# A change to a kernel

A Trainium2 kernel in raw Bass. Each change is traced through the code before it is run; then its result is given, and at the end why.

## The inputs

From the reference program:

~~~python
D_MODEL = 1024
BATCH = 1
SEQ = 256
DEPTH = 1
CHUNK = 64
D_MIX = D_MODEL
D_CONV = D_MIX // 2
CONV_K = 3
D_SSM = D_MIX - D_CONV
SSM_HEADDIM = 64
SSM_HEADS = D_SSM // SSM_HEADDIM
SSM_GROUPS = 2
SSM_STATE = 128
SSM_CONV_K = 4
D_XBC = D_SSM + 2 * SSM_GROUPS * SSM_STATE
D_IN_PROJ = 3 * D_CONV + D_SSM + D_XBC + SSM_HEADS
N_EXPERTS = 64
TOP_K = 8
N_EXPERT_GROUPS = 8
TOPK_GROUPS = 4
D_EXPERT = 256
D_SHARED = 256
ROUTED_SCALE = 2.5
EPS = 1e-6
kernel_name = "hybrid_conv_ssd_moe_adaln_block"
_drawn_inputs = setup_inputs
def setup_inputs(seed: int = 0) -> dict:
    key = jax.random.key(seed)
    ks = iter(jax.random.split(key, 32))
    L = DEPTH
    def nrm(shape, scale):
        return jax.random.normal(next(ks), shape, jnp.float32) * scale
    x = nrm((BATCH, SEQ, D_MODEL), 1.0)
    c = nrm((BATCH, D_MODEL), 1.0)
    w_ada = nrm((L, D_MODEL, 6 * D_MODEL), 0.5 * D_MODEL ** -0.5)
    b_ada = nrm((L, 6 * D_MODEL), 0.02)
    norm_mix_g = 1.0 + nrm((L, D_MODEL), 0.02)
    w_in = nrm((L, D_MODEL, D_IN_PROJ), D_MODEL ** -0.5)
    conv_a_w = nrm((L, CONV_K, D_CONV), CONV_K ** -0.5)
    ssm_conv_w = nrm((L, SSM_CONV_K, D_XBC), SSM_CONV_K ** -0.5)
    ssm_conv_b = nrm((L, D_XBC), 0.02)
    dt0 = jnp.exp(jax.random.uniform(next(ks), (L, SSM_HEADS), jnp.float32, math.log(1e-3), math.log(1e-1)))
    ssm_dt_bias = dt0 + jnp.log(-jnp.expm1(-dt0))
    ssm_a_log = jnp.log(jax.random.uniform(next(ks), (L, SSM_HEADS), jnp.float32, 1.0, 16.0))
    ssm_d = 1.0 + nrm((L, SSM_HEADS), 0.1)
    ssm_norm_g = 1.0 + nrm((L, D_SSM), 0.02)
    w_out = nrm((L, D_MIX, D_MODEL), D_MIX ** -0.5)
    norm_ffn_g = 1.0 + nrm((L, D_MODEL), 0.02)
    w_router = nrm((L, D_MODEL, N_EXPERTS), D_MODEL ** -0.5)
    router_bias = nrm((L, N_EXPERTS), 0.01)
    we_gate = nrm((L, N_EXPERTS, D_MODEL, D_EXPERT), D_MODEL ** -0.5)
    we_up = nrm((L, N_EXPERTS, D_MODEL, D_EXPERT), D_MODEL ** -0.5)
    we_down = nrm((L, N_EXPERTS, D_EXPERT, D_MODEL), D_EXPERT ** -0.5)
    ws_gate = nrm((L, D_MODEL, D_SHARED), D_MODEL ** -0.5)
    ws_up = nrm((L, D_MODEL, D_SHARED), D_MODEL ** -0.5)
    ws_down = nrm((L, D_SHARED, D_MODEL), D_SHARED ** -0.5)
    norm_final_g = 1.0 + nrm((D_MODEL,), 0.02)
    return {"x": x, "c": c, "w_ada": w_ada, "b_ada": b_ada, "norm_mix_g": norm_mix_g,
            "w_in": w_in, "conv_a_w": conv_a_w, "ssm_conv_w": ssm_conv_w, "ssm_conv_b": ssm_conv_b,
            "ssm_dt_bias": ssm_dt_bias, "ssm_a_log": ssm_a_log, "ssm_d": ssm_d, "ssm_norm_g": ssm_norm_g,
            "w_out": w_out, "norm_ffn_g": norm_ffn_g, "w_router": w_router, "router_bias": router_bias,
            "we_gate": we_gate, "we_up": we_up, "we_down": we_down,
            "ws_gate": ws_gate, "ws_up": ws_up, "ws_down": ws_down, "norm_final_g": norm_final_g}
def setup_inputs(seed=0):
    import zlib
    import numpy as np
    out = dict(_drawn_inputs(seed))
    spreads = {}
    factors = {}
    for name, (base, spread) in spreads.items():
        noise = np.random.default_rng([zlib.crc32(name.encode()), seed]).standard_normal(out[name].shape)
        drawn = base * np.exp(spread * noise) if base else spread * noise
        out[name] = __import__('jax').numpy.asarray(drawn.astype(out[name].dtype))
    for name, factor in factors.items():
        out[name] = (out[name] * factor).astype(out[name].dtype)
    return out
~~~

## The kernel

This version passes the check below. Parts that the changes do not touch are left out, as marked.

~~~python
from contextlib import ExitStack
import concourse.bass as bass
from concourse import mybir
# ... lines 4 to 10 stand in the diff
AX = mybir.AxisListType
D = 1024
KD = D // P
TT = 2
TOK = TT * P
# ... lines 16 to 26 left out
NE = 64
# ... lines 28 to 31 left out
FT = FE // P
# ... lines 33 to 57 left out
UNIT_OF = [i for i, unit in enumerate(UNITS) for _ in unit]
FIRST_POS = [UNIT_OF.index(i) for i in range(len(UNITS))]
# ... lines 60 to 71 left out
ROWS_OF = [ROWS[KIND[p]][EXPERTS[p].index(q)] for q, p in enumerate(POS_OF)]
# ... lines 73 to 83 left out
A, I, O, S = "ada", "in", "out", "shared"
LOADS = [(A, 0, 0), (A, 1, 1), (A, 2, 2), (I, 3, 3), (I, 2, 0), (A, 3, 1), (A, 4, 2), (I, 1, 1), (A, 5, 2),
         (I, 0, 3), (A, 6, 2), (O, 0, 0), (O, 1, 1), (A, 7, 2), (S, 0, 3), (A, 8, 2)]
ADA_COLS = 2 * D
# ... lines 88 to 101 left out
def build(nc, x, c, w_ada, b_ada, norm_mix_g, w_in, conv_a_w, ssm_conv_w, ssm_conv_b, ssm_dt_bias,
          ssm_a_log, ssm_d, ssm_norm_g, w_out, norm_ffn_g, w_router, router_bias, we_gate, we_up,
          we_down, ws_gate, ws_up, ws_down, norm_final_g, out):
    with ExitStack() as ctx:
        def sb(name, shape, dt=F32):
            return ctx.enter_context(nc.sbuf_tensor(name, shape, dt))
        def sem(name):
            return ctx.enter_context(nc.semaphore(name))
        ring = sb("ring", [P, NSLOT - 1, SLOTW])
        X = sb("X", [P, TT, D])
        hT_at = nc.sbuf_base
        hT = sb("hT", [P, KD, TOK])
        MOD = sb("MOD", [P, 6 * D])
        gffn_at = nc.sbuf_base
        gffn = sb("gffn", [P, D])
        gfin = sb("gfin", [P, D])
        arena_at = nc.sbuf_base
        arena = sb("arena", [P, 13352])
# ... lines 120 to 126 left out
        tokrow = arena[:, 13352 - TOK:13352]
# ... lines 128 to 159 left out
        PS = ctx.enter_context(nc.psum_tensor("PS", [P, 8, 512], F32))
        o = [0]
        def part(n):
            o[0] += n
            return arena[:, o[0] - n:o[0]]
        XPf = part(XB * 260)
        XP = XPf.rearrange("p (b n) -> p b n", b=XB)
        CU = XPf[:, 0:CBLK * TOK].rearrange("p (b n) -> p b n", b=CBLK)
        CB = XPf[:, CBLK * TOK:2 * CBLK * TOK].rearrange("p (b n) -> p b n", b=CBLK)
        XC = part(XB * TOK).rearrange("p (b n) -> p b n", b=XB)
        SZ = part(CBLK * TOK).rearrange("p (b n) -> p b n", b=CBLK)
        CC = part(CBLK * 258).rearrange("p (b n) -> p b n", b=CBLK)
        DTX = part(TT * DS).rearrange("p (t n) -> p t n", t=TT)
        prm = DTX[0:R_END, 0, 0:P]
        Ef = part(3 * NH * P)
        E = Ef.rearrange("p (h v n) -> p v h n", v=3, h=NH)
        YC = part(KD * TOK).rearrange("p (b n) -> p b n", b=KD)
        CBT = part(3 * NG * P).rearrange("p (v g n) -> p v g n", v=3, g=NG)
        XN = YC.rearrange("p b n -> p (b n)").rearrange("p (t n) -> p t n", t=TT)
        T1 = Ef[:, 0:2 * D].rearrange("p (t n) -> p t n", t=TT)
        SQ = Ef[:, 0:CBLK * TOK].rearrange("p (b n) -> p b n", b=CBLK)
        RSB = Ef[:, CBLK * TOK:CBLK * TOK + 2 * TOK].rearrange("p (b n) -> p b n", b=2)
        AB = MOD[:, 0:TT * NH * P].rearrange("p (t h n) -> p t h n", t=TT, h=NH)
# ... lines 183 to 189 stand in the diff
        HTT = part(2 * FE).rearrange("p (b n) -> p b n", b=2)
        y_at = arena_at + 4 * o[0]
        o[0] += 2 * D
# ... lines 193 to 208 stand in the diff
        W64 = TT * NE
        score = part(W64).rearrange("p (t e) -> p t e", t=TT)
        sel = part(W64).rearrange("p (t e) -> p t e", t=TT)
        msel = part(W64).rearrange("p (t e) -> p t e", t=TT)
        maskf = part(W64).rearrange("p (t e) -> p t e", t=TT)
        gates = part(W64).rearrange("p (t e) -> p t e", t=TT)
        top8 = part(TT * NGR * 8).rearrange("p (t g j) -> p t g j", t=TT, g=NGR)
        gs = part(TT * NGR).rearrange("p (t g) -> p t g", t=TT)
        grank = part(TT * NGR).rearrange("p (t g) -> p t g", t=TT)
        g8 = part(TT * NGR).rearrange("p (t g) -> p t g", t=TT)
        m8 = part(TT * 8).rearrange("p (t j) -> p t j", t=TT)
        maskb = part(W64 // 2).bitcast(BF16).rearrange("p (t e) -> p t e", t=TT)
        cmp = part(NE)
        capb = XTf[:, 2 * D:2 * D + P]
# ... lines 223 to 283 left out
        ya_ready = sem("ya_ready")
# ... lines 285 to 292 stand in the diff
        score_ready = sem("score_ready")
# ... lines 294 to 320 left out
        hid_ready = sem("hid_ready")
# ... lines 322 to 329 stand in the diff
        more_cap_ps = sem("more_cap_ps")
# ... lines 331 to 338 left out
        more_hid = sem("more_hid")
# ... lines 340 to 347 stand in the diff
        fin_ms = sem("fin_ms")
# ... lines 349 to 355 left out
        def bank(b):
            return PS[:, b, :]
# ... lines 358 to 366 left out
        def down_w(s):
            return slot_mem(s)[:, GU:GU + FT * D].rearrange("p (c n) -> p c n", c=FT)
        def gu_cols(w, k, c=None):
            cols = w[:, :, k, :].rearrange("p a (n c) -> p a c n", c=FT)
            return cols if c is None else cols[:, :, c, :]
        def parts_before(p):
            return sum(2 if kind in (WIDE, MIXED) else 1 for kind in KIND[:p])
# ... lines 374 to 383 left out
        def gather_steps(p):
            i, place = UNIT_OF[p], p - FIRST_POS[UNIT_OF[p]]
            steps = max(1, len(UNITS[i]) - 1)
            if i + 1 == len(UNITS) or place >= steps:
                return [], []
            n = KD // 2 // steps
            pairs = list(range(place * n, place * n + n))
            return pairs[:n // 2], pairs[n // 2:]
        def xt_bank(n):
            return 4 + n % 2 if n < 4 else 4
# ... lines 394 to 397 left out
        def halves(p):
            return 2 if KIND[p] in (WIDE, MIXED) else 1
        def y_part(y, p, h):
            c0 = 512 * (halves(p) - 1 - h)
            return y[:, c0:c0 + 512]
        @block.sync
        def _(sp):
# ... lines 405 to 412 left out
            for n, (what, j, s) in enumerate(LOADS):
# ... lines 414 to 434 left out
                elif what == O:
                    user[s] = (mix_ps, 2 * TT)
                    k0, k1 = OUT_K[j]
                    sp.dma_start(ring[:, s, 0:(k1 - k0) * D].rearrange("p (k n) -> p k n", n=D),
# ... lines 439 to 453 left out
            for q in range(FIXED, NE):
# ... lines 455 to 458 left out
                elif s == NSLOT - 1:
                    sp.wait_ge(h2_ready, TT)
# ... lines 461 to 466 left out
                if before is not None:
                    if q - 1 >= NSLOT:
                        sp.wait_ge(down_ps, parts_before(POS_OF[PROC[q - 1 - NSLOT]] + 1))
# ... lines 470 to 473 left out
            sp.wait_ge(down_ps, parts_before(POS_OF[PROC[NE - 1 - NSLOT]] + 1))
# ... lines 475 to 490 left out
        def _(pool):
# ... lines 492 to 499 left out
            pool.memset(MOD[:, 2 * D:6 * D], 0.0).then_inc(mod_zero, 1)
# ... lines 501 to 511 left out
            link(pool.iota(tokid[:], pattern=[[P, TT]], base=-TOK, channel_multiplier=1,
# ... lines 513 to 521 left out
            link(pool.iota(tokrow, pattern=[[1, TOK]], base=0, channel_multiplier=0,
# ... lines 523 to 531 left out
            link(pool.memset(capcol[0:1, :], float(ROWS_OF[0])))
            link(pool.iota(idcol[:], pattern=[[0, 1]], base=1, channel_multiplier=1,
# ... lines 534 to 546 stand in the diff
                               pattern=[[0, 2], [1000, 2], [1, 32]], base=-1000 * sub,
                               channel_multiplier=0, allow_small_or_imprecise_dtypes=True))
# ... lines 549 to 555 left out
            for i in range(len(UNITS)):
                if i:
                    pool.wait_ge(slot_ps, i)
                for u, q in enumerate(of_unit(i)):
# ... lines 560 to 563 left out
                for u, q in enumerate(of_unit(i)):
# ... lines 565 to 567 left out
        def _(act):
# ... lines 569 to 578 left out
            act.dma_start(prm[R_BA:R_END, :], b_ada[0, 0:2 * D].rearrange("(b q) -> b q", q=P)).then_inc(params_in, 16)
# ... lines 580 to 594 left out
            act.copy(COL[:], PS[:, 7, 0:R_END]).then_inc(col_ready, 1)
            act.wait_ge(xnT_ps, 1)
            for b in range(4):
                act.copy(hT[:, 2 * b:2 * b + 2, :].rearrange("p k n -> p (k n)"), bank(2 + b)).then_inc(xnT_ready, 1)
            act.wait_ge(mod_zero, 1)
            act.dma_start(MOD[0:1, 2 * D:6 * D], b_ada[0:1, 2 * D:6 * D]).then_inc(bada_in, 16)
# ... lines 601 to 605 left out
            for half in range(2):
                act.dma_start(dskip[HD * half:HD * half + HD, :],
                              ssm_d[0].rearrange("(b q) -> q b", q=2)[half].partition_broadcast(HD),
# ... lines 609 to 626 left out
            for q, m in enumerate(ORDER):
# ... lines 628 to 630 left out
                src = PS[:, 2 + q % QB, 0:TOK]
                if m >= 16:
                    act.copy(XP[:, m - 16, SK - 1:SK - 1 + TOK], src).then_inc(proj_evac, 1)
                elif m >= 12:
                    act.activation(SZ[:, m - 12, :], src, ACT.Silu).then_inc(proj_evac, 1)
                elif m >= 8:
                    act.copy(CU[:, m - 8, :], src).then_inc(proj_evac, 1)
                elif m >= 4:
                    act.copy(CC[:, m - 4, CK - 1:CK - 1 + TOK], src).then_inc(proj_evac, 1)
                else:
                    act.copy(CB[:, m, :], src).then_inc(proj_evac, 1)
# ... lines 642 to 651 left out
            def copy_mod_rows(rows):
                for r in rows:
                    act.wait_ge(modrow_ps, r + 1)
# ... lines 655 to 663 stand in the diff
            for t in range(TT):
# ... lines 665 to 671 left out
                act.wait_ge(h2_ready, t + 1)
                act.wait_ge(h2T_ps, t + 1)
# ... lines 674 to 685 stand in the diff
                act.copy(HTT[:, t, :], PS[:, 5, 0:FE]).then_inc(shT_ready, 1)
# ... lines 687 to 689 left out
            def copy_xT(i, pairs):
                for j in pairs:
                    if j % 2 == 0:
                        _, w = unit_cols(i)
                        act.wait_ge(xT_ps, 4 * i + j + 1)
                        act.copy(XT[:, i % 2, 2 * j:2 * j + 2, 0:w],
                                 bank(xt_bank(4 * i + j)).rearrange("p (k n) -> p k n", k=2)[:, :, 0:w]).then_inc(xT_act, 1)
            def silu_gate(p):
                w = FE // 2 * halves(p)
# ... lines 699 to 702 left out
            def copy_hidT(p):
# ... lines 704 to 712 stand in the diff
            for p in range(NPOS):
                if p + 1 < NPOS:
                    silu_gate(p + 1)
                else:
# ... lines 717 to 727 stand in the diff
                    with act.Fori(0, NE) as e:
                        for half in range(2):
                            act.wait_ge(more_xT_ps, e * 2 + (2 * NE * r + half + 1))
                            act.copy(XTf[:, 512 * half:512 * half + 512], bank(4)).then_inc(more_xT, 1)
                        act.wait_ge(more_gu, e + (NE * r + 1))
                        act.activation(SG[:, 0, :], PS[:, 6, 0:FE], ACT.Silu).then_inc(more_sg, 1)
                        act.wait_ge(more_hidT_ps, e + (NE * r + 1))
# ... lines 735 to 741 stand in the diff
                act.wait_ge(fin_ss, t + 1)
# ... lines 743 to 746 left out
        def _(dve):
# ... lines 748 to 766 left out
            link(dve.tensor_scalar(small[:, 2:4], small[:, 0:2], 1.0 / D, EPS, ALU.mult, ALU.add), ms_ready)
# ... lines 768 to 770 left out
            dve.tensor_copy(mod1, bank(1)).then_inc(mod1_ready, 1)
# ... lines 772 to 786 left out
            dve.tensor_copy(dtrow, PS[:, 1, 0:TOK]).then_inc(dtrow_ready, 1)
# ... lines 788 to 813 left out
            evac = {m: q + 1 for q, m in enumerate(ORDER)}
            def conv(b):
                dve.wait_ge(proj_evac, evac[16 + b])
                w = [COL[:, R_CS + k * XB + b:R_CS + k * XB + b + 1] for k in range(SK)]
                link(dve.tensor_scalar(XC[:, b, :], XP[:, b, 0:TOK], w[0], None, ALU.mult))
                for k in range(1, SK):
                    link(dve.scalar_tensor_tensor(out=XC[:, b, :], in0=XP[:, b, k:k + TOK], scalar=w[k],
                                                  in1=XC[:, b, :], op0=ALU.mult, op1=ALU.add),
                         conv_ready if k == SK - 1 else None)
            def gated_conv(b):
                dve.wait_ge(proj_evac, max(evac[4 + b], evac[8 + b], evac[b]))
                cc = CC[:, b, CK - 1:CK - 1 + TOK]
                link(dve.tensor_tensor(cc, cc, CU[:, b, :], ALU.mult))
                w = [COL[:, R_CA + k * CBLK + b:R_CA + k * CBLK + b + 1] for k in range(CK)]
                link(dve.tensor_scalar(YC[:, b, :], CC[:, b, 0:TOK], w[0], None, ALU.mult))
                for k in range(1, CK):
                    link(dve.scalar_tensor_tensor(out=YC[:, b, :], in0=CC[:, b, k:k + TOK], scalar=w[k],
# ... lines 831 to 843 left out
            link(dve.tensor_tensor(csv[:, 3 * NH:4 * NH], csv[:, 2 * NH:3 * NH], csv[:, 0:NH], ALU.subtract), cs_ready)
# ... lines 845 to 848 left out
            for t in range(TT):
                signal(dve.tensor_tensor(DTX[:, t, :].rearrange("p (h n) -> p h n", h=NH),
                                         bank(t).rearrange("p (h n) -> p h n", h=NH),
                                         dt_[:, t * NH:(t + 1) * NH].unsqueeze(2).to_broadcast([P, NH, HD]),
                                         ALU.mult), dtx_ready)
            for t in range(TT):
                dve.wait_ge(csrow_ps, t + 1)
                for v in ([0] if t == 0 else [2, 1]):
                    for h in range(NH):
                        src = PS[:, h // 4, (h % 4) * P:(h % 4) * P + P]
                        if v != 1:
                            ins = dve.tensor_scalar(E[:, v, h, :], src, csv[:, t * NH + h:t * NH + h + 1], 0.0,
                                                    ALU.subtract, ALU.min)
# ... lines 862 to 911 left out
            for t in range(TT):
                for h in range(2):
                    r = 2 * t + h
                    cols = slice(512 * h, 512 * h + 512)
                    dve.wait_ge(mix_ps, r + 1)
                    link(dve.tensor_tensor(T1[:, t, cols], bank(2 + r), MOD[:, 2 * D + 512 * h:2 * D + 512 * h + 512],
                                           ALU.mult))
                    link(dve.tensor_tensor(X[:, t, cols], X[:, t, cols], T1[:, t, cols], ALU.add), x2_ready)
                if t == 0:
                    dve.wait_ge(gains_in, 16 * 3)
                    dve.wait_ge(modrow_ready, 6)
                    link(dve.scalar_tensor_tensor(out=MOD[:, 4 * D:5 * D], in0=MOD[:, 4 * D:5 * D], scalar=1.0, in1=gffn[:],
                                                  op0=ALU.add, op1=ALU.mult))
                link(dve.tensor_tensor(T1[:, t, :], X[:, t, :], MOD[:, 4 * D:5 * D], ALU.mult))
                dve.wait_ge(ss_ready, TT + t + 1)
                link(dve.tensor_scalar(small[:, 2 + t:3 + t], small[:, t:t + 1], 1.0 / D, EPS, ALU.mult, ALU.add),
# ... lines 928 to 930 left out
                link(dve.scalar_tensor_tensor(out=H2P[:, t, :], in0=T1[:, t, :], scalar=small[:, 8 + t:9 + t],
                                              in1=MOD[:, 3 * D:4 * D], op0=ALU.mult, op1=ALU.add), h2_ready)
# ... lines 933 to 961 left out
            def gather_matrix(i):
                where, _ = unit_cols(i)
                dve.wait_ge(cur_copied, staged(i))
                for u, q in enumerate(of_unit(i)):
                    c0, c1 = where[q]
                    for t in range(TT):
                        dve.tensor_scalar(G[:, i % 2, t, c0:c1], slots[:, 0:c1 - c0], rank_col(q, u, t), None,
                                          ALU.is_equal).then_inc(gmat_ready, 1)
            def one_hots(i):
# ... lines 971 to 973 left out
                for u, q in enumerate(of_unit(i)):
# ... lines 975 to 981 left out
            def decode(i):
                dve.wait_ge(slot_ps, i + 1)
                n = len(UNITS[i])
                cols = slice(FIRST_POS[i], FIRST_POS[i] + n)
                ps = PS[:, 7, SLOT_COL:SLOT_COL + n * NCOL].rearrange("p (e c) -> p e c", e=n)
                dve.tensor_scalar(tokf[:, cols], ps[:, :, 0], float(TOK), None, ALU.add).then_inc(slot_ready, 1)
                dve.tensor_reduce(gate[:, cols], ps[:, :, 1:4], AX.X, ALU.add).then_inc(slot_ready, 1)
# ... lines 989 to 1008 left out
            def overflow_flag():
                ncol, kcol, rank, more, cap = (keycol[0:NE, i:i + 1] for i in range(5))
                dve.wait_ge(ranks_read, 1)
                for n, rows in enumerate((96, 64, 32)):
# ... lines 1013 to 1019 left out
            def copy_xT(i, pairs):
                for j in pairs:
                    if j % 2 == 1:
                        _, w = unit_cols(i)
                        dve.wait_ge(xT_ps, 4 * i + j + 1)
                        dve.tensor_copy(XT[:, i % 2, 2 * j:2 * j + 2, 0:w],
                                        bank(xt_bank(4 * i + j)).rearrange("p (k n) -> p k n", k=2)[:, :, 0:w]
                                        ).then_inc(xT_dve, 1)
            def hidden(p):
                w = FE // 2 * halves(p)
                dve.wait_ge(sg_ready, p + 1)
                dve.scalar_tensor_tensor(out=HID[:, p % 2, 0:w], in0=SG[:, p % 2, 0:w], scalar=gate[:, p:p + 1],
                                         in1=PS[:, 6, w:2 * w], op0=ALU.mult, op1=ALU.mult).then_inc(hid_ready, 1)
# ... lines 1033 to 1042 stand in the diff
            overflow_flag()
            link(dve.tensor_tensor(gates, score, maskf, ALU.mult))
# ... lines 1045 to 1049 left out
            for part_no in range(3):
                rt = RT[:, :, :, 1 + part_no]
                link(dve.tensor_copy(rt, gates), rt_ready)
                if part_no < 2:
                    link(dve.tensor_tensor(gates, gates, rt, ALU.subtract))
# ... lines 1055 to 1062 left out
            for p in range(NPOS):
                i, place = UNIT_OF[p], p - FIRST_POS[UNIT_OF[p]]
                if place == 0:
# ... lines 1066 to 1070 left out
                if place == 0 and i + 1 < len(UNITS):
                    decode(i + 1)
                for part_no, pairs in enumerate(gather_steps(p)):
                    copy_xT(i + 1, pairs)
                    if part_no == 0:
                        scatter_matrix(p)
# ... lines 1077 to 1084 stand in the diff
                dve.tensor_copy(capb[0:NE, :], keycol[0:NE, 4:5].to_broadcast([NE, P])).then_inc(more_cap, 1)
                dve.wait_ge(more_cap_ps, 1)
                for t in range(TT):
                    dve.tensor_tensor(rankm[:, t, :], rankm[:, t, :], PS[:, 7, 0:NE], ALU.subtract).then_inc(more_cap, 1)
                dve.wait_ge(more_cap, 1 + TT)
                dve.memset(small[:, 13:14], 0.0).then_inc(more_done, 1)
                for r in range(2):
# ... lines 1092 to 1094 left out
                    with dve.Fori(0, NE) as e:
                        for t in range(TT):
                            dve.tensor_scalar(onehot[:, t, 0, :], slots[:], rankm[:, t, bass.ds(e, 1)], None,
                                              ALU.is_equal).then_inc(more_onehot, 1)
                            dve.tensor_scalar(G[:, 0, t, 0:P], slots[:], rankm[:, t, bass.ds(e, 1)], None,
# ... lines 1100 to 1102 left out
                        dve.tensor_scalar(tokf[:, 0:1], PS[:, 7, 0:1], float(TOK), None, ALU.add).then_inc(more_slot, 1)
                        dve.tensor_reduce(gate[:, 0:1], PS[:, 7, 1:4], AX.X, ALU.add).then_inc(more_slot, 1)
                        dve.wait_ge(more_slot, e * 2 + (2 * NE * r + 2))
                        dve.tensor_scalar(SCAT[:, 0, :], tokrow, tokf[:, 0:1], None,
                                          ALU.is_equal).then_inc(more_scat, 1)
                        dve.wait_ge(more_sg, e + (NE * r + 1))
# ... lines 1109 to 1119 stand in the diff
            dve.wait_ge(summed, NPOS)
            dve.wait_ge(modrow_ready, 8)
            for t in range(TT):
                link(dve.tensor_tensor(SH[:, t, :].rearrange("p (a n) -> p a n", a=2), PS[:, 2 * t:2 * t + 2, :],
                                       MOD[:, 5 * D:6 * D].rearrange("p (a n) -> p a n", a=2), ALU.mult))
                link(dve.tensor_tensor(X[:, t, :], X[:, t, :], SH[:, t, :], ALU.add), fin_ss)
            for t in range(TT):
                dve.wait_ge(ss_ready, 2 * TT + t + 1)
                link(dve.tensor_scalar(small[:, 2 + t:3 + t], small[:, t:t + 1], 1.0 / D, EPS, ALU.mult, ALU.add),
# ... lines 1129 to 1134 left out
        def _(pe):
# ... lines 1136 to 1138 left out
            def ada_rows(part_no):
                n = load_no(A, part_no)
                k0, k1 = ADA_K[part_no]
# ... lines 1142 to 1151 left out
            for k in range(KD):
                for t in range(TT):
                    m = pe.transpose(PS[:, 2 + k // 2, (k % 2) * TOK + t * P:(k % 2) * TOK + t * P + P],
# ... lines 1155 to 1165 left out
            def dt_rows():
                for k in range(KD):
                    g = k % 4
                    m = pe.matmul(PS[32 * g:32 * g + 32, 1, 0:TOK], w3[:, k, LASTP - 32:LASTP], hT[:, k, :],
# ... lines 1170 to 1177 left out
            def project(q):
# ... lines 1179 to 1186 left out
                for k in range(KD):
                    if q == 0:
                        pe.wait_ge(h1_odd if k % 2 else h1_ready, k // 2 + 1)
                    mm = pe.matmul(PS[:, 2 + q % QB, 0:TOK], w[:, k, (m % 6) * P:(m % 6) * P + P], hT[:, k, :],
# ... lines 1191 to 1204 left out
            def cs_rows(t):
# ... lines 1206 to 1209 left out
                for half in range(2):
                    m = pe.matmul(bank(half), ones[:], AB[:, t, 4 * half:4 * half + 4, :], start=True, stop=True)
# ... lines 1212 to 1219 left out
            def y_heads():
                pe.wait_ge(wts_ready, 3 * NG)
                for h in range(NH):
                    b, r = h // 2, (h % 2) * HD
                    c0 = (b % 2) * TOK
                    lhs = [DTX[:, t, h * HD:(h + 1) * HD] for t in range(TT)]
                    pe.matmul(PS[r:r + HD, b // 2, c0:c0 + TOK], lhs[0], E[:, 0:2, h, :], start=True, stop=False)
                    m = pe.matmul(PS[r:r + HD, b // 2, c0 + P:c0 + TOK], lhs[1], E[:, 2, h, :], start=False, stop=True)
                m.then_inc(y_ps, 1)
            def y_squares():
                pe.wait_ge(sq_ready, 1)
                for b in range(CBLK):
                    m = pe.matmul(PS[:, 7, 0:TOK], ones[:], SQ[:, b, :], start=(b == 0), stop=(b == CBLK - 1))
# ... lines 1233 to 1253 left out
            def mod_rows(r):
                c0 = 2 * D + 512 * r
# ... lines 1256 to 1258 left out
                pe.matmul(bank(r % 2), ones[:], MOD[:, c0:c0 + 512], start=True, stop=True).then_inc(modrow_ps, 1)
# ... lines 1260 to 1262 left out
            def h2_transposes(t):
                pe.wait_ge(x2_ready, 2 * t + 2)
                pe.wait_ge(h2_ready, t + 1)
                for k in range(KD):
                    m = pe.transpose(PS[:, 2 + 2 * t + k // 4, (k % 4) * P:(k % 4) * P + P],
                                     H2P[:, t, k:D:KD], ident[:])
# ... lines 1269 to 1280 left out
            for t in range(TT):
                for h in range(2):
                    for place, k in enumerate(OUT_ORDER):
                        j = 0 if k < OUT_K[0][1] else 1
                        n = load_no(O, j)
                        if t == 0 and h == 0 and k < CBLK:
                            pe.wait_ge(ya_ready, place - CBLK + 1)
                        w = ring[:, slot_of(n), 0:6 * D].rearrange("p (k n) -> p k n", n=D)
                        m = pe.matmul(bank(2 + 2 * t + h), YC[:, k, t * P:(t + 1) * P],
                                      w[:, k - OUT_K[j][0], 512 * h:512 * h + 512],
                                      start=(place == 0), stop=(place == KD - 1))
# ... lines 1292 to 1296 left out
            def shared_gate_up(t, ks):
                for k in ks:
                    m = pe.matmul(bank(6 - 2 * t).rearrange("p (a c n) -> p a c n", a=2, c=FT), hT[:, k, t * P:(t + 1) * P],
                                  gu_cols(gu_w(slot_of(ns)), k), start=(k == 0), stop=(k == KD - 1))
                if ks[-1] == KD - 1:
                    m.then_inc(sgu_ps, 1)
# ... lines 1303 to 1309 left out
            def shared_down(t):
                pe.wait_ge(shT_ready, t + 1)
                w = down_w(slot_of(ns))
                for h in range(2):
                    for cc in range(FT):
                        m = pe.matmul(bank(2 * t + h), HTT[:, t, cc * P:(cc + 1) * P], w[:, cc, 512 * h:512 * h + 512],
                                      start=(cc == 0), stop=(cc == FT - 1))
                m.then_inc(sy_ps, 1)
            def slot_values(i):
# ... lines 1319 to 1323 left out
                for place in range(len(UNITS[i])):
                    qs = EXPERTS[FIRST_POS[i] + place]
                    for q in qs:
                        u = us.index(q)
                        for t in range(TT):
                            m = pe.matmul(PS[:, 7, SLOT_COL + place * NCOL:SLOT_COL + (place + 1) * NCOL],
# ... lines 1330 to 1332 left out
            def gather(i, pairs):
                for j in pairs:
                    _, w = unit_cols(i)
# ... lines 1336 to 1353 stand in the diff
                c0, c1 = cols_of(p)
# ... lines 1355 to 1360 left out
                for k in range(KD):
                    if KIND[p] == WIDE:
                        m = pe.matmul(bank(6).rearrange("p (a c n) -> p a c n", a=2, c=FT), xt[:, k, :], gu_cols(w[0], k),
# ... lines 1364 to 1380 left out
            def hidden_transposes(p):
                pe.wait_ge(hid_ready, p + 1)
                for cc in range(halves(p)):
                    m = pe.transpose(PS[:, 7, cc * P:(cc + 1) * P], HID[:, p % 2, cc * P:(cc + 1) * P], ident[:])
                m.then_inc(hidT_ps, 1)
            def down(p, half):
                if half == 0:
# ... lines 1388 to 1394 stand in the diff
                        m = pe.matmul(bank(5), HTT[:, p % 2, cc * P:(cc + 1) * P],
                                      w[0][:, cc, 512 * half:512 * half + 512], start=(cc == 0), stop=(cc == FT - 1))
                    elif KIND[p] == MIXED:
                        for r0, r1, u in ((0, 32, 0), (32, 64, 0), (64, 96, 0), (96, 128, 1)):
                            m = pe.matmul(PS[r0:r1, 5, :], HTT[:, p % 2, cc * P + r0:cc * P + r1],
                                          w[u][:, cc, 512 * half:512 * half + 512], start=(cc == 0),
# ... lines 1401 to 1405 left out
                    else:
                        for g in range(4):
                            c, sub = g // 2, g % 2
                            m = pe.matmul(PS[32 * g:32 * g + 32, 5, :],
                                          HTT[:, p % 2, 64 * cc + 32 * sub:64 * cc + 32 * sub + 32],
# ... lines 1411 to 1429 stand in the diff
                mod_rows(r)
            pe.wait_ge(gains_in, 16 * 3)
            logits(0)
# ... lines 1433 to 1441 stand in the diff
            pe.matmul(PS[:, 7, 0:NE], trib[:], maskb[:, 0, :], start=True, stop=True)
# ... lines 1443 to 1445 left out
            pe.matmul(PS[:, 7, 2 * NE:3 * NE], onesb[:], maskb[:, 1, :], start=False, stop=True)
# ... lines 1447 to 1457 stand in the diff
            shared_hidden_transposes(1)
# ... lines 1459 to 1474 left out
            for p in range(NPOS):
                i, place = UNIT_OF[p], p - FIRST_POS[UNIT_OF[p]]
# ... lines 1477 to 1479 left out
                if place == 0 and i + 1 < len(UNITS):
# ... lines 1481 to 1483 left out
                if p and not halves(p) > halves(p - 1):
# ... lines 1485 to 1487 left out
                if p and halves(p) > halves(p - 1):
                    add_up(p - 1)
                if place == 0 and i + 1 < len(UNITS):
# ... lines 1491 to 1493 left out
                if halves(p) == 2:
# ... lines 1495 to 1497 left out
            with pe.If(over > 0):
                pe.wait_ge(more_cap, 1)
                pe.matmul(PS[:, 7, 0:NE], capb[0:NE, :], ident[0:NE, 0:NE], start=True, stop=True).then_inc(more_cap_ps, 1)
                for r in range(2):
                    with pe.Fori(0, NE) as e:
# ... lines 1503 to 1507 left out
                        for half in range(2):
                            if half:
                                pe.wait_ge(more_xT, e * 2 + (2 * NE * r + 1))
# ... lines 1511 to 1520 stand in the diff
                        for k in range(KD):
                            m = pe.matmul(bank(6).rearrange("p (a c n) -> p a c n", a=2, c=FT), XTf[:, k * P:(k + 1) * P],
# ... lines 1523 to 1527 left out
                        m.then_inc(more_hidT_ps, 1)
# ... lines 1529 to 1548 stand in the diff
_INS = ["x", "c", "w_ada", "b_ada", "norm_mix_g", "w_in", "conv_a_w", "ssm_conv_w", "ssm_conv_b", "ssm_dt_bias",
        "ssm_a_log", "ssm_d", "ssm_norm_g", "w_out", "norm_ffn_g", "w_router", "router_bias", "we_gate", "we_up",
        "we_down", "ws_gate", "ws_up", "ws_down", "norm_final_g"]
_OUTS = [((1, 256, 1024), "float32")]
def kernel(**inputs):
# ... lines 1554 to 1563 left out
    for i, (shape, dtype) in enumerate(_OUTS):
# ... lines 1565 to 1569 left out
~~~

## The check

Each version is built for the chip and then run in the instruction-level simulator with its race detector on. The run must end, and the outputs must be finite and agree with the reference within bounds. A version can fail by a data race, a semaphore race, a deadlock, NaN or inf, wrong values, a read of memory that it has not written, or a refusal by the build. The simulator fills memory that was never written with NaN and refuses most reads of bytes that still belong to an earlier tile. The race detector takes semaphore waits and drains, with what follows from them, as order. Queue order serves between TensorE's matmuls and transposes, except in the row-tile case below; on another engine it does not order a compute instruction's write after an earlier compute instruction's read, whatever the distance. It also counts as data races, when nothing orders them, two engines on one PSUM bank and 32-partition quadrant, reads included; two matmuls from different row tiles of one tiling mode into one bank and quadrant; and two Pool instructions in which different Q7 cores both read or both write the same 16 partitions, the cores being counted from each operand's start partition. A wait on an engine's compute instruction covers its earlier compute instructions. Most reads of SBUF or PSUM bytes last written under another tensor's name are refused, padding included.

## Change 1, to the kernel above

~~~diff
--- before.py
+++ after.py
@@ -4,7 +4,6 @@
 P = 128
 F32 = mybir.dt.float32
 BF16 = mybir.dt.bfloat16
-F32R = mybir.dt.float32r
 U32 = mybir.dt.uint32
 ALU = mybir.AluOpType
 ACT = mybir.ActivationFunctionType
@@ -183,7 +182,6 @@
         mod1 = Ef[:, 0:512]
         dtrow = Ef[:, 1024:1024 + TOK]
         o[0] = 0
-        h2_at = arena_at
         o[0] = 2 * TT * D
         SG = part(2 * FE).rearrange("p (b n) -> p b n", b=2)
         HID = part(2 * FE).rearrange("p (b n) -> p b n", b=2)
@@ -193,16 +191,12 @@
         XTf = part(2 * KD * 256)
         XT = XTf.rearrange("p (b k n) -> p b k n", b=2, k=KD)
         scratch_at = o[0]
-        o[0] = 9256
-        H2P = part(2 * D).rearrange("p (t n) -> p t n", t=TT)
+        H2P = arena[:, 0:2 * D].rearrange("p (t n) -> p t n", t=TT)
         SH = XTf[:, 0:TT * D].rearrange("p (t n) -> p t n", t=TT)
-        H2HI = nc.alloc_sbuf_tensor_at("H2HI", [P, TT, D], F32R, offset=h2_at)
-        H2LO = nc.alloc_sbuf_tensor_at("H2LO", [P, TT, D], F32R, offset=h2_at + 4 * TT * D)
-        YHI = nc.alloc_sbuf_tensor_at("YHI", [P, D], F32R, offset=y_at)
-        YLO = nc.alloc_sbuf_tensor_at("YLO", [P, D], F32R, offset=y_at + 4 * D)
-        G = nc.alloc_sbuf_tensor_at("G", [P, 2, TT, 256], F32R, offset=gffn_at)
+        Y = nc.alloc_sbuf_tensor_at("Y", [P, D], F32, offset=y_at)
+        G = nc.alloc_sbuf_tensor_at("G", [P, 2, TT, 256], F32, offset=gffn_at)
         mod4_at = hT_at + 4 * (KD * TOK + 4 * D)
-        SCAT = nc.alloc_sbuf_tensor_at("SCAT", [P, 2, TOK], F32R, offset=mod4_at)
+        SCAT = nc.alloc_sbuf_tensor_at("SCAT", [P, 2, TOK], F32, offset=mod4_at)
         onehot = nc.alloc_sbuf_tensor_at("onehot", [P, TT, MAXE, P], BF16, offset=arena_at + 4 * scratch_at)
         ring4 = nc.alloc_sbuf_tensor_at("ring4", [P, GU + FT * D], F32, offset=hT_at)
         o[0] = scratch_at
@@ -285,8 +279,6 @@
         mix_ps = sem("mix_ps")
         x2_ready = sem("x2_ready")
         h2_ready = sem("h2_ready")
-        h2hi_ready = sem("h2hi_ready")
-        h2lo_ready = sem("h2lo_ready")
         h2T_ps = sem("h2T_ps")
         h2T_ready = sem("h2T_ready")
         logit_ps = sem("logit_ps")
@@ -322,8 +314,7 @@
         hidT_ps = sem("hidT_ps")
         hidT_ready = sem("hidT_ready")
         down_ps = sem("down_ps")
-        yhi_ready = sem("yhi_ready")
-        ylo_ready = sem("ylo_ready")
+        y_ready = sem("y_ready")
         scat_ready = sem("scat_ready")
         summed = sem("summed")
         more_cap = sem("more_cap")
@@ -340,8 +331,7 @@
         more_hidT_ps = sem("more_hidT_ps")
         more_hidT = sem("more_hidT")
         more_down_ps = sem("more_down_ps")
-        more_yhi = sem("more_yhi")
-        more_ylo = sem("more_ylo")
+        more_y = sem("more_y")
         more_scat = sem("more_scat")
         more_done = sem("more_done")
         fin_ss = sem("fin_ss")
@@ -534,13 +524,6 @@
                            allow_small_or_imprecise_dtypes=True))
             for n, rank in enumerate(RANK):
                 pool.memset(rankof[:, n:n + 1], float(rank)).then_inc(sort_consts, 1)
-            for t in range(TT):
-                pool.wait_ge(h2_ready, t + 1)
-                pool.wait_ge(h2hi_ready, t + 1)
-                pool.tensor_tensor(H2LO[:, t, :].rearrange("p (k q) -> p k q", k=KD),
-                                   H2P[:, t, :].rearrange("p (q k) -> p k q", k=KD),
-                                   H2HI[:, t, :].rearrange("p (k q) -> p k q", k=KD).bitcast(F32),
-                                   ALU.subtract).then_inc(h2lo_ready, 1)
             pool.wait_ge(logit_ps, TT)
             for sub in range(2):
                 link(pool.iota(slotsp[:, sub, :].rearrange("p (c s n) -> p c s n", c=2, s=2),
@@ -655,9 +638,6 @@
                     act.copy(MOD[:, 2 * D + 512 * r:2 * D + 512 * r + 512],
                              bank(r % 2)).then_inc(modrow_ready, 1)
             copy_mod_rows(range(6))
-            def high_part(t):
-                act.copy(H2HI[:, t, :].rearrange("p (k q) -> p k q", k=KD),
-                         H2P[:, t, :].rearrange("p (q k) -> p k q", k=KD)).then_inc(h2hi_ready, 1)
             def shared_silu(t):
                 act.wait_ge(sgu_ps, t + 1)
                 act.activation(SG[:, t, :], PS[:, 6 - 2 * t, 0:FE], ACT.Silu).then_inc(ssg_ready, 1)
@@ -674,12 +654,9 @@
                 act.copy(hT[:, 0:4, t * P:(t + 1) * P], PS[:, 2 + 2 * t, :].rearrange("p (k n) -> p k n", k=4))
                 act.copy(hT[:, 4:8, t * P:(t + 1) * P],
                          PS[:, 3 + 2 * t, :].rearrange("p (k n) -> p k n", k=4)).then_inc(h2T_ready, 1)
-                if t == 0:
-                    high_part(0)
             act.wait_ge(logit_ps, TT)
             act.activation(score, PS[:, 7, 0:TT * NE].rearrange("p (t e) -> p t e", t=TT),
                            ACT.Sigmoid).then_inc(score_ready, 1)
-            high_part(1)
             shared_silu(0)
             def shared_hT(t):
                 act.wait_ge(shT_ps, t + 1)
@@ -704,9 +681,9 @@
                 w = FE // 2 * halves(p)
                 act.wait_ge(hidT_ps, p + 1)
                 act.copy(HTT[:, p % 2, 0:w], PS[:, 7, 0:w]).then_inc(hidT_ready, 1)
-            def y_high(p, h):
+            def y_copy(p, h):
                 act.wait_ge(down_ps, parts_before(p) + h + 1)
-                act.copy(y_part(YHI, p, h), bank(5)).then_inc(yhi_ready, 1)
+                act.copy(y_part(Y, p, h), bank(5)).then_inc(y_ready, 1)
             copy_xT(0, range(4))
             silu_gate(0)
             copy_hidT(0)
@@ -717,11 +694,11 @@
                     act.activation(small[:, 15:16], ident[:, 0:1], ACT.Sqrt)
                 for pairs in gather_steps(p):
                     copy_xT(UNIT_OF[p] + 1, pairs)
-                y_high(p, 0)
+                y_copy(p, 0)
                 if p + 1 < NPOS:
                     copy_hidT(p + 1)
                 if halves(p) == 2:
-                    y_high(p, 1)
+                    y_copy(p, 1)
             over = act.value_load(oflag[0:1, 0:1], min_val=0, max_val=1)
             with act.If(over > 0):
                 for r in range(2):
@@ -735,7 +712,7 @@
                         act.copy(HTT[:, 0, :], PS[:, 7, 0:FE]).then_inc(more_hidT, 1)
                         for half in range(2):
                             act.wait_ge(more_down_ps, e * 2 + (2 * NE * r + half + 1))
-                            act.copy(YHI[:, 512 * half:512 * half + 512], bank(5)).then_inc(more_yhi, 1)
+                            act.copy(Y[:, 512 * half:512 * half + 512], bank(5)).then_inc(more_y, 1)
             with act.Else():
                 act.nop()
             for t in range(TT):
@@ -1033,10 +1010,6 @@
             def scatter_matrix(p):
                 dve.tensor_scalar(SCAT[:, p % 2, :], tokrow, tokf[:, p:p + 1], None,
                                   ALU.is_equal).then_inc(scat_ready, 1)
-            def y_low(p, h):
-                dve.wait_ge(yhi_ready, parts_before(p) + h + 1)
-                dve.tensor_tensor(y_part(YLO, p, h), bank(5), y_part(YHI, p, h).bitcast(F32),
-                                  ALU.subtract).then_inc(ylo_ready, 1)
             sort_experts()
             shared_hidden(1)
             gather_matrix(0)
@@ -1077,8 +1050,6 @@
                 if place == 1 and i + 2 < len(UNITS):
                     gather_matrix(i + 2)
                     one_hots(i + 2)
-                for h in range(halves(p)):
-                    y_low(p, h)
             over = dve.value_load(oflag[0:1, 0:1], min_val=0, max_val=1)
             with dve.If(over > 0):
                 dve.wait_ge(summed, NPOS)
@@ -1109,11 +1080,6 @@
                         dve.scalar_tensor_tensor(out=HID[:, 0, :], in0=SG[:, 0, :], scalar=gate[:, 0:1],
                                                  in1=PS[:, 6, FE:2 * FE], op0=ALU.mult,
                                                  op1=ALU.mult).then_inc(more_hid, 1)
-                        for half in range(2):
-                            cols = slice(512 * half, 512 * half + 512)
-                            dve.wait_ge(more_yhi, e * 2 + (2 * NE * r + half + 1))
-                            dve.tensor_tensor(YLO[:, cols], bank(5), YHI[:, cols].bitcast(F32),
-                                              ALU.subtract).then_inc(more_ylo, 1)
                         dve.wait_ge(more_done, e + (NE * r + 2))
             with dve.Else():
                 dve.nop()
@@ -1336,18 +1302,15 @@
                     n = 4 * i + j
                     if j == 0:
                         pe.wait_ge(gmat_ready, 2 * sum(len(of_unit(u)) for u in range(i + 1)))
-                        pe.wait_ge(h2hi_ready, TT)
-                        pe.wait_ge(h2lo_ready, TT)
+                        pe.wait_ge(h2_ready, TT)
                     last = max([m for m in range(n) if xt_bank(m) == xt_bank(n)], default=None)
                     if last is not None:
                         pe.wait_ge(xT_dve if last % 2 else xT_act, last // 2 + 1)
                     for half in range(2):
                         k = 2 * j + half
                         for t in range(TT):
-                            for part_no, h2 in enumerate((H2HI, H2LO)):
-                                m = pe.matmul(PS[:, xt_bank(n), 256 * half:256 * half + w], h2[:, t, k * P:(k + 1) * P],
-                                              G[:, i % 2, t, 0:w], start=(t == 0 and part_no == 0),
-                                              stop=(t == TT - 1 and part_no == 1))
+                            m = pe.matmul(PS[:, xt_bank(n), 256 * half:256 * half + w], H2P[:, t, k:D:KD],
+                                          G[:, i % 2, t, 0:w], start=(t == 0), stop=(t == TT - 1))
                     m.then_inc(xT_ps, 1)
             def gate_up(p):
                 i = UNIT_OF[p]
@@ -1388,7 +1351,7 @@
                     pe.wait_ge(hidT_ready, p + 1)
                     for q in EXPERTS[p]:
                         pe.wait_ge(down_loaded[SLOT[q]], 16 * USE[q])
-                pe.wait_ge(ylo_ready, parts_before(p) + half)
+                pe.wait_ge(y_ready, parts_before(p) + half)
                 w = [down_w(SLOT[q]) for q in EXPERTS[p]]
                 for cc in range(FT):
                     if KIND[p] == WIDE:
@@ -1411,19 +1374,17 @@
                                           w[sub][:, cc, 512 * c:512 * c + 512], start=(cc == 0), stop=(cc == FT - 1))
                 m.then_inc(down_ps, 1)
             def add_up(p):
-                pe.wait_ge(ylo_ready, parts_before(p + 1))
+                pe.wait_ge(y_ready, parts_before(p + 1))
                 pe.wait_ge(scat_ready, p + 1)
                 for t in range(TT):
-                    for y in (YHI, YLO):
-                        for c in range(2):
-                            if halves(p) == 2:
-                                m = pe.matmul(bank(2 * t + c), SCAT[:, p % 2, t * P:(t + 1) * P],
-                                              y_part(y, p, c), start=False, stop=True,
-                                              skip_group_check=True)
-                            else:
-                                m = pe.matmul(bank(2 * t + c), SCAT[64 * c:64 * c + 64, p % 2, t * P:(t + 1) * P],
-                                              y[64 * c:64 * c + 64, 0:512], start=False, stop=True,
-                                              skip_group_check=True)
+                    for c in range(2):
+                        if halves(p) == 2:
+                            m = pe.matmul(bank(2 * t + c), SCAT[:, p % 2, t * P:(t + 1) * P], y_part(Y, p, c),
+                                          start=False, stop=True, skip_group_check=True)
+                        else:
+                            m = pe.matmul(bank(2 * t + c), SCAT[64 * c:64 * c + 64, p % 2, t * P:(t + 1) * P],
+                                          Y[64 * c:64 * c + 64, 0:512], start=False, stop=True,
+                                          skip_group_check=True)
                 m.then_inc(summed, 1)
             h2_transposes(0)
             for r in range(6, 8):
@@ -1433,9 +1394,9 @@
             pe.wait_ge(loaded[slot_of(ns)], loaded_count(ns))
             shared_gate_up(0, range(0, 1))
             h2_transposes(1)
-            shared_gate_up(0, range(1, 3))
+            shared_gate_up(0, range(1, 2))
             logits(1)
-            shared_gate_up(0, range(3, KD))
+            shared_gate_up(0, range(2, KD))
             shared_gate_up(1, range(0, 1))
             pe.wait_ge(mask_ready, 1)
             pe.wait_ge(score_ready, 1)
@@ -1447,11 +1408,11 @@
             pe.matmul(PS[0:NE, 7, 3 * NE:3 * NE + 2], maskb[:, 0, :], onesb[:, 0:2], start=True, stop=False)
             pe.matmul(PS[0:NE, 7, 3 * NE:3 * NE + 2], maskb[:, 1, :], onesb[:, 0:2], start=False,
                       stop=True).then_inc(rank_ps, 1)
-            shared_gate_up(1, range(1, 3))
+            shared_gate_up(1, range(1, 2))
             pe.wait_ge(sort_in, 1)
             pe.matmul(PS[0:1, 2, 0:NE - FIXED], idcol[0:NE, :], pick[0:NE, 0:NE - FIXED], start=True,
                       stop=True).then_inc(order_ps, 1)
-            shared_gate_up(1, range(3, KD))
+            shared_gate_up(1, range(2, KD))
             shared_hidden_transposes(0)
             pe.wait_ge(modrow_ready, 8)
             shared_down(0)
@@ -1511,10 +1472,8 @@
                             for place in range(4):
                                 k = 4 * half + place
                                 for t in range(TT):
-                                    for part_no, h2 in enumerate((H2HI, H2LO)):
-                                        m = pe.matmul(PS[:, 4, place * P:(place + 1) * P], h2[:, t, k * P:(k + 1) * P],
-                                                      G[:, 0, t, 0:P], start=(t == 0 and part_no == 0),
-                                                      stop=(t == TT - 1 and part_no == 1))
+                                    m = pe.matmul(PS[:, 4, place * P:(place + 1) * P], H2P[:, t, k:D:KD],
+                                                  G[:, 0, t, 0:P], start=(t == 0), stop=(t == TT - 1))
                             m.then_inc(more_xT_ps, 1)
                         pe.wait_ge(more_xT, e * 2 + (2 * NE * r + 2))
                         pe.wait_ge(more_loaded, e * 48 + (48 * NE * r + 48))
@@ -1529,20 +1488,19 @@
                         pe.wait_ge(more_hidT, e + (NE * r + 1))
                         for half in range(2):
                             if half:
-                                pe.wait_ge(more_ylo, e * 2 + (2 * NE * r + 1))
+                                pe.wait_ge(more_y, e * 2 + (2 * NE * r + 1))
                             for cc in range(FT):
                                 m = pe.matmul(bank(5), HTT[:, 0, cc * P:(cc + 1) * P],
                                               down_w(0)[:, cc, 512 * half:512 * half + 512], start=(cc == 0),
                                               stop=(cc == FT - 1))
                             m.then_inc(more_down_ps, 1)
-                        pe.wait_ge(more_ylo, e * 2 + (2 * NE * r + 2))
+                        pe.wait_ge(more_y, e * 2 + (2 * NE * r + 2))
                         pe.wait_ge(more_scat, e + (NE * r + 1))
                         for t in range(TT):
-                            for y in (YHI, YLO):
-                                for c in range(2):
-                                    m = pe.matmul(bank(2 * t + c), SCAT[:, 0, t * P:(t + 1) * P],
-                                                  y[:, 512 * c:512 * c + 512], start=False, stop=True,
-                                                  skip_group_check=True)
+                            for c in range(2):
+                                m = pe.matmul(bank(2 * t + c), SCAT[:, 0, t * P:(t + 1) * P],
+                                              Y[:, 512 * c:512 * c + 512], start=False, stop=True,
+                                              skip_group_check=True)
                         m.then_inc(more_done, 1)
             with pe.Else():
                 pe.nop()
~~~

### Trace

1. Hunks in order.
 - `F32R` and `h2_at` go.
 - `H2P` moves from arena column 9256 to `arena[:, 0:2 * D]`. `H2HI`, `H2LO`, `YHI` and `YLO` go. `Y` appears at `y_at`. `G` and `SCAT` become F32.
 - Semaphores: `h2hi_ready` and `h2lo_ready` go; `y_ready` and `more_y` replace the hi/lo pairs.
 - Pool loses the `H2LO` subtraction, ACT loses `high_part`, and `y_high` becomes `y_copy`.
 - DVE loses `y_low` and the overflow subtraction.
 - PE: gather, add_up and the overflow loop read `H2P` and `Y`, and `down` waits `y_ready`; the `shared_gate_up` ranges shift from 1..3 to 1..2.

2. Arena offsets. XB = 8, CBLK = 4, NH = 8.
 - First layout: XPf 0-2080, XC to 4128, SZ to 5152, CC to 6184, DTX to 7208, Ef to 10280, YC to 12328, CBT to 13096, then tokrow to 13352.
 - Second layout: SG at 4096, HID 4608, HTT 5120, `y_at` 5632, XTf 7680-11776, scratch from 11776.
 - New H2P is 0-2048, clear of SG and of everything after it. T1 is 7208-9256, so the H2P write does not overlap its own input.

3. Do the H2P writes at 0-2048 race with the old users, CU (0-1024) and CB (1024-2048)? CU and XP are written by ACT and read by DVE in `gated_conv` and `conv`. CB feeds the YC product behind `ya_ready` (its line is left out). PE waits `ya_ready` before the mix matmuls, and DVE runs `dve.wait_ge(mix_ps, r + 1)` before `link(dve.scalar_tensor_tensor(out=H2P[:, t, :] ...` . The readers precede the write through that wait, so the order does not lean on the DVE queue.

4. Does H2P survive until the last gather? H2HI held these same columns until the overflow loop, so a write there after `high_part` would already have damaged it. A junk output by ACT in the left-out 665-671 would precede `ss_ready`, for which DVE waits before it writes that token tile. H2P is a view of `arena`, written and read under that name, so no stale name arises.

5. Layout and legality. Old: H2HI block k held elements q*8+k, through `"p (q k) -> p k q"`. New: `H2P[:, t, k:D:KD]`, the same 128 elements, and the operand `h2_transposes` already takes. Both operands are fp32 and output goes to fp32 PSUM. `start=(t == 0)`, `stop=(t == TT - 1)` now bound two matmuls instead of four. Values gain nothing bad: one fp32 product replaces hi plus lo.

6. XTf no longer overlaps H2P but does overlap T1 and YC. `copy_xT(0)` writes after `xT_ps`, and gather(0) waits `pe.wait_ge(h2_ready, TT)`, which covers DVE's last read of T1 and, through `mix_ps`, the YC reads. Ordered.

7. Counts of `y_ready`. `y_copy` increments once per part. `down(p, half)` waits parts_before(p) + half: p = 0, half 0 waits 0; a two-part p = 0, half 1 waits 1, met by `y_copy(0, 0)`. Bank 5 now has ACT as its only reader, so this wait closes the bank reuse. `add_up(p)` waits parts_before(p + 1), every part of p; the last waits the full total, which ACT delivers.

8. Is Y overwritten while `add_up` reads it? With one part, `y_part` is columns 0-512; with two, h = 0 gives 512-1024 and h = 1 gives 0-512. Stepping from one part to two, `add_up(p - 1)` comes late, but `y_copy(p, 0)` writes the other half; `down(p, 1)` follows `add_up`, and `y_copy(p, 1)` waits for it. Otherwise `add_up(p - 1)` stands in the earlier branch (its body is left out). ACT wrote YHI under these very `down_ps` waits, with only the name different. Stage order on ACT is unchanged and edges only vanish, so no cycle is created.

9. What did `y_low` give DVE? It waited `yhi_ready`, hence `down_ps`, hence PE's earlier `add_up`. Does `scatter_matrix(p)`, writing `SCAT[:, p % 2, :]`, still follow `add_up(p - 2)`?
 - The call of `hidden(p + 1)` must lie in left-out 1066-1070: had it stood in trip p + 1, old `y_low(p, 1)` would have waited on ACT behind `copy_hidT(p + 1)`, a deadlock.
 - `hidden(p + 1)` waits `sg_ready` p + 2. On ACT that silu follows `y_copy(p - 1, last)`, which waited on `down(p - 1, last)`, and that follows `add_up(p - 2)` on PE. Middle trips are covered.

10. Last trip, p = NPOS - 1: no `hidden` follows and `gather_steps` returns empty lists, yet `scatter_matrix` is still called. The last printed wait is `sg_ready` NPOS, which covers `down(NPOS - 3)` but not evidently `add_up(NPOS - 3)`. That one needs something in 1066-1070, such as a wait on `summed`, a semaphore incremented by every `add_up` though the printed final use asks only for NPOS. Five lines are hidden there, more than a `place == 0` body and `hidden` need. The place is left open; nothing printed decides it.

11. Other DVE writes that leaned on `y_low`. `gather_matrix(i + 2)` reuses G[i % 2]: `copy_xT(i)` for j = 3 waited `xT_ps` 4i + 4, so gather(i) is done. `hidden(p)` rewrites HID[p % 2]: `sg_ready` follows `copy_hidT(p - 1)` on ACT, past the transposes of p - 2. `decode` reads bank 7 after `slot_ps`; its guard against the next transposes on PE is in left-out lines, and `y_low` stood after `decode` in the trip.

12. What did PE lose in `ylo_ready`? Bank 5 is also `xt_bank` for n = 1 and 3, read by DVE in `copy_xT(0)`; gate_up(0) needs those copies in XT before down(0), though its wait is left out. SCAT has its own `scat_ready` wait.

13. Row tiles in `add_up` at one-part positions: c = 0 uses partitions 0-63 into banks 0 and 2, c = 1 uses 64-127 into banks 1 and 3. One row tile per bank among these, so no PSUM collision between them of the kind the Trainium skill's PSUM page describes between row tiles.

14. Pool: after the removal, `pool.wait_ge(logit_ps, TT)` still covers h2 through PE. ACT: `shared_silu(0)` has its own `sgu_ps` wait.

15. PE ranges: t = 0 runs 0, then 1, then 2..7; t = 1 likewise. All eight k are run once, k = 0 starts, k = 7 increments `sgu_ps`. The `sort_in` wait comes one matmul group earlier, but `sort_experts` needs ranks already issued, and `sgu_ps` for t = 0 fired before.

16. Overflow loop: `more_y` gains 2 per expert; PE waits e*2 + 1 and e*2 + 2, matching the old `more_ylo`. DVE still waits `more_done` before reusing SCAT.

17. Weighing. Placement, counts, names and arithmetic hold. The riskiest new access is the last write of SCAT without `y_low` before it; middle trips close on `dve.wait_ge(sg_ready, p + 1)` inside `hidden`, the last only on unseen lines. A data race there is the sole serious alternative; the forecast is a pass.

Verdict before the run: it passes the check (chance of passing: 80 in 100).

### Result

The version failed with a data race.

~~~text
RaceCondition: Single-core race (core 0)
WRITE(SCAT_51) without proper synchronization with prior op READ(SCAT_51) which is PE instruction #2321, but this WRITE is only synchronized with PE instructions through #2320.
Prior Instruction I-8076 :  PE Matmult wait:S[scat_ready]>=42 out=[dt.float32@PS_set:[[4096, 128], [1, 512]]] in=[dt.float32@Y_49_set:[[1024, 64], [1, 512]], dt.float32@SCAT_51_set+256:[[512, 64], [1, 128]]] start_tensor_calc=False stop_tensor_calc=True tile_size=(64, 128) tile_position=(0, 0) 
Current Instruction I-4930 : DVE TensorScalarPtr out=[dt.float32@SCAT_51_set+256:[[512, 128], [1, 256]]] in=[dt.float32@arena_set+13096:[[13352, 128], [1, 256]], dt.float32@tokf_set+43:[[44, 128], [1, 1]]] op0=AluOpType.is_equal reverse0=False op1=AluOpType.bypass reverse1=False apply_transpose=False is_tensor_scalar_addr=False is_scalar_tensor_tensor=False is_tensor_tensor_scan=False negate_second_output=False  update:S[scat_ready]++1
~~~

## Trying a fix

Step 10 found it: `tokf_set+43` makes the write `scatter_matrix(43)`, the last trip, and `scat_ready` >= 42 makes PE #2321 part of `add_up(41)`. Deleting `y_low` removed the order. `scatter_matrix(p)` must wait for `add_up(p - 2)`, whose `summed` count is p - 1.

~~~diff
--- before.py
+++ after.py
@@ -1009,4 +1009,6 @@
                                          in1=PS[:, 6, w:2 * w], op0=ALU.mult, op1=ALU.mult).then_inc(hid_ready, 1)
             def scatter_matrix(p):
+                if p > 1:
+                    dve.wait_ge(summed, p - 1)
                 dve.tensor_scalar(SCAT[:, p % 2, :], tokrow, tokf[:, p:p + 1], None,
                                   ALU.is_equal).then_inc(scat_ready, 1)
~~~

Each `add_up` adds one to `summed` after its last read of SCAT, so count p - 1 covers `add_up(p - 2)`. No new cycle is expected: the old `y_low(p - 1)` already held DVE behind `down(p - 1)`, which PE issues after `add_up(p - 2)`. Reuse of SCAT in the overflow loop has its own waits. What remains is a second race in unseen lines, such as bank 7 around `decode`; the run reached the last position without one. Chance of passing: 93 in 100.

The patched version passed the check.

The pass confirms that a wait on `summed` at count p - 1 closes the race, and the check reports none behind it; the patched version was not run on a chip. The patch cures the fault and keeps the whole change. By step 9 the middle trips were ordered already, so there the wait likely adds nothing. The forecast's order of `down(p - 1)` after `add_up(p - 2)` rests partly on left-out lines.

## Why change 1 failed

The rule comes from the check's text: on an engine other than TensorE, and between engines, a write needs a path of semaphore waits or drains from the earlier read of the same bytes. Before the change, `y_low` of trip 42 gave that path: its `yhi_ready` wait led through ACT's `down_ps` wait to PE, past the older `add_up`. The PE call order is left out, but the first kernel passed, and `y_low` held the only wait that the change removed from DVE before this write.

The Trainium skill's architecture page also calls unsynced concurrent access to the same memory a real hazard, so a chip could read overwritten one-hot values if DVE ran ahead.

The trace in hindsight. Step 10 reached the exact pair, the last `scatter_matrix` against `add_up(NPOS - 3)`. It then pointed to a possible wait on `summed` because five lines seemed too many, and left the place open; step 17 turned that into a pass.

The printed code weighed the other way. `scatter_matrix` holds no wait, the printed DVE waits on `summed` stand only after the loop, and the diff deletes `y_low`, the link that had ordered this write. A deleted wait with no printed successor is evidence of a race; a guessed one closes nothing.

Step 9's middle-trip argument agrees with a message that names the last trip. Step 8 leaned partly on ACT having written YHI under the same waits, which holds only if no deleted wait had helped; the patched version passes with those waits unchanged. Step 7's "only reader" of bank 5 holds for the outputs of `down` alone: DVE also reads that bank in `copy_xT(0)`, as step 12 says.

To carry over. When a change deletes an instruction together with its wait, list each later access that leaned on that wait, on that engine or on one that waits for it, above all each write to a reused buffer, and find the path of waits or drains that now covers the earlier access, here the buffer's last reader, especially in the last trip, where a pipelined neighbour such as `hidden(p + 1)` is absent.
